# A change to a kernel

A Trainium2 kernel in Tile. Each change is traced through the code before it is run; then its result is given, and at the end why.

## The inputs

From the reference program:

~~~python
D_MODEL = 1024
BATCH = 1
SEQ = 256
DEPTH = 2
MEM_LEN = 256
N_BRANCHES = 4
MIX_WIDTH = D_MODEL // N_BRANCHES
HEAD_DIM = 64
MIX_HEADS = MIX_WIDTH // HEAD_DIM
NSA_CMP_LEN = 32
NSA_CMP_STRIDE = 16
NSA_SLC_LEN = 64
NSA_TOP_N = 8
NSA_WINDOW = 512
Q_BLOCK = 128
FORCE_BONUS = 1e4
N_BUCKETS = 32
MAX_DISTANCE = 128
RET_CHUNK = 128
ROPE_BASE = 10000.0
RET_NORM_EPS = 1e-5
RWKV_DECAY_LORA = 32
RWKV_AAA_LORA = 32
RWKV_GATE_LORA = 64
RWKV_GN_EPS = 64e-5
RWKV_SIZES = (MIX_WIDTH, MIX_WIDTH, MIX_WIDTH, RWKV_DECAY_LORA, RWKV_AAA_LORA, RWKV_GATE_LORA)
RWKV_COLS = sum(RWKV_SIZES)
CONV_WIDTH = 3
XA_HEADS = 4
XA_HEAD_DIM = D_MODEL // XA_HEADS
D_FF = 4 * D_MODEL
IN_SIZES = (MIX_WIDTH, 6 * HEAD_DIM, 3 * MIX_HEADS, 4 * MIX_WIDTH, RWKV_COLS, 3 * MIX_WIDTH, N_BRANCHES * D_MODEL)
IN_COLS = sum(IN_SIZES)
RMS_EPS = 1e-6
NEG_INF = -1e30
DEPTH_2 = 1
D_MIX = D_MODEL
SB_HEAD_DIM = 64
D_SB = D_MIX // 2
SB_HEADS = D_SB // SB_HEAD_DIM
BLOCK_Q = 128
LRU_BLOCKS = 4
def setup_inputs(seed=0):
    out = dict(first_inputs(seed))
    for name, value in second_inputs(seed + 1).items():
        if name != "x":
            out[name + "_2"] = value
    return out
def setup_inputs(seed=0):
    import zlib
    import numpy as np
    out = dict(_drawn_inputs(seed))
    spreads = {}
    factors = {'nsa_cmp_pe': 4.692,
     'ret_norm_g': 5.121,
     'rwkv_w2': 3.081,
     'rwkv_a0': 2.768,
     'rwkv_k_k': 5.525,
     'rwkv_k_a': 4.495,
     'rwkv_ln_g': 5.468,
     'rwkv_ln_b': 5.367,
     'ln_xa_pre': 2.763,
     'ln_xa_post': 2.814,
     'ln_mlp_pre': 2.766,
     'ln_mlp_post': 2.922,
     'q_norm_g_2': 8.0,
     'k_norm_g_2': 6.375,
     'lru_conv_b_2': 6.573,
     'lru_wa_2': 2.692,
     'lru_ba_2': 22.869,
     'lru_bx_2': 8.0,
     'conf_dw_b_2': 5.305,
     'conf_ln_g_2': 4.628,
     'conf_ln_b_2': 64.0,
     'conf_pw_b_2': 6.47,
     'norm2_g_2': 4.125}
    for name, (base, spread) in spreads.items():
        noise = np.random.default_rng([zlib.crc32(name.encode()), seed]).standard_normal(out[name].shape)
        drawn = base * np.exp(spread * noise) if base else spread * noise
        out[name] = jnp.asarray(drawn.astype(out[name].dtype))
    for name, factor in factors.items():
        out[name] = (out[name] * factor).astype(out[name].dtype)
    return out
~~~

## The kernel

This version passes the check below. Parts that the changes do not touch are left out, as marked.

~~~python
import math
from contextlib import ExitStack, contextmanager
import numpy as np
import concourse.bass as bass
import concourse.tile as tile
from concourse import mybir
F32 = mybir.dt.float32
F32R = mybir.dt.float32r
AF = mybir.ActivationFunctionType
ALU = mybir.AluOpType
AX = mybir.AxisListType
PSUM = bass.MemoryType.PSUM
DRAM = bass.MemoryType.DRAM
P = 128
S = 256
D = 1024
KT = D // P
# ... lines 18 to 22 left out
OHW = 384
LATE = 3
# ... lines 25 to 102 left out
    row, col = t[:, None], a[None, :]
# ... lines 104 to 117 left out
    oh = np.zeros((33, OHW))
# ... lines 119 to 128 left out
        oh[b, j] = 1.0
# ... lines 130 to 166 left out
    put("q_norm", np.tile(f["q_norm_g_2"][0], 2)[:, None])
    put("k_norm", np.tile(f["k_norm_g_2"][0], 2)[:, None])
# ... lines 169 to 176 left out
    def fm(w):
        k, c = w.shape
        return w.reshape(k // P, P, c // P, P).transpose(2, 1, 0, 3).reshape(c // P, P, k // P * P)
# ... lines 180 to 192 left out
        vg = w[:, 1164:1676]
# ... lines 194 to 219 left out
    for n, nm in enumerate(("lru_wa_2", "lru_wx_2")):
# ... lines 221 to 236 left out
    for n, nm in (("eg", "exp_w_gate_2"), ("eu", "exp_w_up_2")):
# ... lines 238 to 242 left out
class KB:
    def __init__(self, ctx, tc, A, out, dbg=None):
        self.ctx = ctx
        self.scope = 1
        self.tc, self.nc, self.A, self.out = tc, tc.nc, A, out
        self.dbg = dbg or {}
        self.uid = 0
        self.xsq = self.last = None
        self.acc = 0
# ... lines 252 to 255 left out
        self.cp = tp("cp", 1)
        self.xp = tp("xp", 2)
        self.psp = {"B": tp("psB", 2, space=PSUM)}
        self.dp = tp("dp", 1, space=DRAM)
    def nm(self, s):
        self.uid += 1
        return f"{s}_{self.uid}"
    def dump(self, name, ap):
        if name in self.dbg:
            self.nc.sync.dma_start(self.dbg[name], ap)
    def dump_x(self, name):
# ... lines 267 to 272 stand in the diff
           "m1": (256, 2), "m2": (518, 6), "m4": (1024, 2), "oo": (512, 4), "g1": (256, 3),
           "s2": (512, 6), "s4": (1024, 4), "a2": (384, 9),
           "e1": (256, 1), "e2": (512, 3), "e4": (1024, 3)}
    def t(self, name, n, dt=F32, bufs=2):
        if n <= 64:
            return self.tp_.tile([P, n], dt, tag=name, name=self.nm(name), bufs=bufs)
        if name[0] == "o" and name[1].isdigit():
            c = "oo"
        else:
            c = {"r_": "r", "ns": "n", "xa": "n", "gt": "g"}.get(name[:2], "m") + ("1" if n <= 256 else "2" if n <= 518 else "4")
        if self.scope == 2 and (name[:3] == "lr_" or name in ("cf_u", "cf_v", "cf_s")):
            return self.ep.tile([P, n], dt, tag="e2" if n == 512 else name, name=self.nm(name), bufs=9 if n == 512 else 1)
        if self.scope == 2:
            c = "a2" if name[:3] == "sb_" and n <= 384 else "se"[self.moe_] + c[1]
        w, b = self.CLS[c]
        return self.tp_.tile([P, w], dt, tag=c, name=self.nm(name), bufs=b)[:, :n]
    def ps(self, pool="A", name="ps"):
        if self.scope == 1 and pool == "A":
            pool = "RRRC"[self.acc % 4]
            self.acc += 1
        return self.psp[pool].tile(
            [P, 512], F32, tag="ps" + pool, name=self.nm(name))
    def V(self, name, i=0, n=1):
        o = VEC[name] + i
        return self.vec[:, o:o + n]
    def C(self, name):
        k, o, n = CST[name]
        return self.cst[k][:, o:o + n]
# ... lines 301 to 311 left out
        t = pool.tile([P, 1024], F32, tag=tag, name=self.nm("raw"), bufs=n_)
        dst = t[:, :n]
# ... lines 314 to 317 left out
    def split(self, raw, n, home=None):
# ... lines 319 to 323 left out
            hi = self.hp.tile([P, 1024], F32R, tag="whi", name=self.nm("whi"))
# ... lines 325 to 328 left out
    def weights(self, src, n, home=None):
        return self.split(self.raw(src, n), n, home)
    def mm(self, out, lhsT, rhs, start, stop, **k):
        return self.nc.tensor.matmul(out, lhsT, rhs, start=start, stop=stop, **k)
    def dense_b(self, out, w, x, nk=KT, off=0):
        wh, wl = w
# ... lines 335 to 341 left out
    def dense_a(self, outs, w, x, k, first, last, tiles=(0, 1)):
        wh, wl = w
        xh, xl = x
        for t in tiles:
            sh = xh[:, k * S + t * P: k * S + t * P + P]
            sl = xl[:, k * S + t * P: k * S + t * P + P]
            for (o, wo, n) in outs[t]:
                self.mm(o, sh, wh[:, wo:wo + n], first, False)
                self.mm(o, sh, wl[:, wo:wo + n], False, False)
            for (o, wo, n) in outs[t]:
                self.mm(o, sl, wh[:, wo:wo + n], False, last)
    def dense_a1024(self, src_k, x, nk, name, homes=(None,) * LATE):
        ps = [[self.ps("A", name) for _ in range(2)] for _ in range(2)]
        outs = [[(ps[t][n], n * 512, 512) for n in range(2)] for t in range(2)]
        late = []
        for k in range(nk):
            n = k - nk + len(homes)
            w = self.weights(src_k(k), 1024, homes[n] if n >= 0 else None)
            if n < 0:
                self.dense_a(outs, w, x, k, k == 0, False)
            else:
                late.append((k, w))
        for t in range(2):
            for k, w in late:
                self.dense_a(outs, w, x, k, k == 0, k == nk - 1, (t,))
        return ps
# ... lines 368 to 375 stand in the diff
    def to_fm_part(self, T, xn, gain, name, kp, pool):
        nc = self.nc
        hi, lo = T
        ps = self.ps(pool, name)
        for kk in range(2):
            for t in range(2):
                nc.tensor.transpose(ps[:, kk * S + t * P: kk * S + t * P + P],
                                    xn[t][:, (2 * kp + kk) * P:(2 * kp + kk + 1) * P], self.C("ident"))
        for kk in range(2):
            k = 2 * kp + kk
            src, h = ps[:, kk * S:(kk + 1) * S], hi[:, k * S:(k + 1) * S]
            i1 = nc.scalar.activation(h, src, AF.Copy, scale=self.V(gain, k))
            i2 = nc.vector.scalar_tensor_tensor(lo[:, k * S:(k + 1) * S], src, self.V(gain, k),
                                                h.bitcast(F32), op0=ALU.mult, op1=ALU.subtract)
            if k < AFTER:
                self.last = i1.ins, i2.ins
    def sumsq(self, x, ss, n):
        return self.sumsq_ps(x[:, n * 512:(n + 1) * 512], ss, n)
    def sumsq_ps(self, src, ss, n):
        junk = self.hp.tile([P, 512], mybir.dt.bfloat16, tag="junk", name=self.nm("junk"), bufs=1)
        return self.nc.scalar.activation(junk, src, AF.Square, scale=1.0 / 32.0, accum_out=ss[:, n:n + 1])
    def rstd(self, ss):
        r = ss[:, 0:1]
        self.nc.vector.scalar_tensor_tensor(r, r, 1e-6, ss[:, 1:2], op0=ALU.add, op1=ALU.add)
# ... lines 400 to 411 stand in the diff
                    self.sumsq(x[t], ss, n)
            else:
                ss = sq[t]
            with self.behind(sq is not None and self.last and t == 0):
                r = self.rstd(ss)
            i1 = nc.vector.tensor_scalar(dst[:, :512], x[t][:, :512], r, None, op0=ALU.mult)
            i2 = nc.scalar.activation(dst[:, 512:], x[t][:, 512:], AF.Copy, scale=r)
            xs.append(dst)
        self.last = i1.ins, i2.ins
        return xs
# ... lines 422 to 424 left out
    def postnorm(self, ps, row, x):
        nc = self.nc
        sq = [self.cp.tile([P, 2], F32, tag="xsq", name=self.nm("xsq"), bufs=4) for _ in range(2)]
        self.last = None
        for t in range(2):
            ss = self.cp.tile([P, 2], F32, tag="po_ss", name=self.nm("po_ss"), bufs=4)
            g = []
            for n in range(2):
                i1 = self.sumsq_ps(ps[t][n], ss, n)
                gn = self.hp.tile([P, 512], F32, tag="pj", name=self.nm("pj"), bufs=2)
                i2 = nc.vector.tensor_tensor(gn, ps[t][n], row[:, n * 512:(n + 1) * 512], op=ALU.mult)
                g.append(gn)
            if t:
                self.last = i1.ins, i2.ins
                with self.behind():
                    self.sumsq(x[0], sq[0], 1)
            r = self.rstd(ss)
            for n in range(2):
                xv = x[t][:, n * 512:(n + 1) * 512]
                nc.vector.scalar_tensor_tensor(xv, g[n], r, xv, op0=ALU.mult, op1=ALU.add)
# ... lines 445 to 489 stand in the diff
            with self.tc.issue_after(self.last[0]), self.tc.issue_after(self.last[1]):
                yield
        else:
            yield
    def row(self, src, name):
        t = self.tp_.tile([P, D], F32, tag=name, name=self.nm(name))
        self.nc.sync.dma_start(t, src.unsqueeze(0).to_broadcast([P, D]))
        return t
    def bcast_row(self, src, n, name, bufs=1):
# ... lines 499 to 501 left out
    def psum_scope(self, st, **pools):
        for k, n in pools.items():
            self.psp[k] = st.enter_context(self.tc.tile_pool(name="ps" + k, bufs=n, space=PSUM))
    def setup(self):
        nc, A = self.nc, self.A
# ... lines 507 to 512 left out
    def setup_late(self):
        nc, A = self.nc, self.A
# ... lines 515 to 519 left out
        nc.scalar.activation(tmp, tmp, AF.Exp, scale=-1.0)
# ... lines 521 to 523 left out
        oh = self.t("rb_oh", OHW)
# ... lines 525 to 537 left out
            ps = self.ps("C", "bias")
# ... lines 539 to 552 left out
        nc.vector.tensor_reduce(mu, src, axis=AX.X, op=ALU.add)
# ... lines 554 to 556 left out
        nc.vector.tensor_tensor(d3, src, mu.unsqueeze(2).to_broadcast([P, 8, 64]), op=ALU.subtract)
        sq = self.t(name + "hs_sq", 512, bufs=1)
# ... lines 559 to 562 left out
        nc.vector.tensor_tensor(d3, d3, var.unsqueeze(2).to_broadcast([P, 8, 64]), op=ALU.mult)
# ... lines 564 to 566 left out
        hi = self.t(name + "h", 512, F32R, bufs=1)
        lo = self.t(name + "l", 512, F32R, bufs=1)
        nc.scalar.activation(hi, ps, AF.Copy)
        nc.vector.tensor_tensor(lo, ps, hi.bitcast(F32), op=ALU.subtract)
        return hi, lo
    def to_o(self, y, name):
        ps = self.ps("C", name)
# ... lines 574 to 578 left out
    def b_tiles(self, l, hT, idx, pool="B"):
        ps = None
# ... lines 581 to 596 left out
    def rwkv(self, l):
        nc, A = self.nc, self.A
        tt, stt, ts = nc.vector.tensor_tensor, nc.vector.scalar_tensor_tensor, nc.vector.tensor_scalar
# ... lines 600 to 602 left out
        M = Dt[:, :7 * S].rearrange("p (j s) -> p j s", j=7)
# ... lines 604 to 607 left out
        r, k, v, lo = M[:, 0:2], M[:, 2:4], M[:, 4:6], M[:, 6]
# ... lines 609 to 634 left out
        act(en, c, AF.Exp, scale=-1.0)
        act(ee, ee, AF.Exp)
        kk, sq = self.t("r_kk", 512), self.t("r_sq", 512)
# ... lines 638 to 656 left out
        tt(kk, kk, pr, op=ALU.mult)
# ... lines 658 to 672 left out
        tt(Bt, kk, a, op=ALU.mult)
        tt(Bt, Bt, en, op=ALU.mult)
        tt(Kt, kp, en, op=ALU.mult)
# ... lines 676 to 698 left out
                    nc.tensor.transpose(ps[:, i * S + j * P:i * S + j * P + P], src, self.C("ident"))
# ... lines 700 to 719 left out
        for i in range(2):
# ... lines 721 to 748 left out
            N, X = self.t("r_n", 256), self.t("r_x", 256)
# ... lines 750 to 801 left out
        g8 = lambda x: x.rearrange("p (g e) -> p g e", g=8)
# ... lines 803 to 841 left out
        py = self.ps("R", "py")
# ... lines 843 to 851 left out
        tt(ys, ys, py, op=ALU.add)
        yn = self.head_stats(g8(ys), 8, 64e-5, "r_")
        return yn, bv, g
    def rwkv_out(self, l, yn, bv, g):
        nc = self.nc
        stt = nc.vector.scalar_tensor_tensor
        ps = self.to_o(yn, "o2")
        hi = self.t("o2h", 512, F32R, bufs=1)
        lo = self.t("o2l", 512, F32R, bufs=1)
# ... lines 861 to 868 left out
    def conv(self, l, hT):
# ... lines 870 to 875 left out
        hi, lo = self.t("o3h", 512, F32R), self.t("o3l", 512, F32R)
        for i, v in self.b_tiles(l, hT, range(8, 14)):
# ... lines 878 to 882 left out
            elif n < 4:
                nc.vector.tensor_tensor(u3[:, j, 2:], Cg[:, js], v, op=ALU.mult)
                nc.scalar.activation(Y[:, js], u3[:, j, 0:S], AF.Copy, scale=self.V(f"conv_w{l}", j))
                for q in (1, 2):
                    nc.vector.scalar_tensor_tensor(Y[:, js], u3[:, j, q:q + S], self.V(f"conv_w{l}", 2 * q + j),
                                                   Y[:, js], op0=ALU.mult, op1=ALU.add)
            else:
                nc.vector.tensor_tensor(Y[:, js], Y[:, js], v, op=ALU.mult)
                nc.scalar.activation(hi[:, js], Y[:, js], AF.Copy)
# ... lines 892 to 909 stand in the diff
                    k = 2 * q + kk
                    self.dense_a([[(ps[t], kk * 512, 512)] for t in range(2)], w, hT, k, k == 0, k == 7)
        vr, gr = self.t("rt_v", 512), self.t("rt_g", 512)
        for t in range(2):
            nc.scalar.activation(vr[:, t * S:(t + 1) * S], ps[t][:, :S], AF.Copy)
            nc.vector.tensor_copy(gr[:, t * S:(t + 1) * S], ps[t][:, S:])
        return vr, gr
    def a_small(self, l, hT):
        nc = self.nc
        ps = self.ps("B", "va2")
        ws = [self.weights(self.A["win_a2"][l, q], 560) for q in range(2)]
        for t in range(2):
            o = ps[:, t * S:t * S + 140]
            for k in range(KT):
                w = ws[k // 4]
                sh = hT[0][:, k * S + t * P:k * S + t * P + P]
                sl = hT[1][:, k * S + t * P:k * S + t * P + P]
                wc = slice((k % 4) * 140, (k % 4) * 140 + 140)
# ... lines 928 to 936 left out
        tt = nc.vector.tensor_tensor
# ... lines 938 to 944 left out
                pu = self.ps("C", "rot")
# ... lines 946 to 953 left out
        po = self.ps("C", "reto")
# ... lines 955 to 960 left out
                pas = [self.ps("C", "att") for _ in range(2)]
# ... lines 962 to 977 left out
        nc.scalar.activation(sg, gr, AF.Tanh, scale=0.5)
        nc.vector.scalar_tensor_tensor(sg, sg, 1.0, gr, op0=ALU.add, op1=ALU.mult)
        nc.vector.scalar_tensor_tensor(yn, yn, 0.5, sg, op0=ALU.mult, op1=ALU.mult)
        self.dump(f"ret{l}", yn)
        ps = self.to_o(yn, "o1")
        hi = self.t("o1h", 512, F32R, bufs=1)
        lo = self.t("o1l", 512, F32R, bufs=1)
# ... lines 985 to 991 left out
        nc, A = self.nc, self.A
        tt, ts = nc.vector.tensor_tensor, nc.vector.tensor_scalar
# ... lines 994 to 999 left out
        kk = self.t("ns_kk", 512)
        q = self.t("ns_q", 512)
        lo, hi = slice(0, 64), slice(64, 128)
# ... lines 1003 to 1019 left out
        nc, A = self.nc, self.A
        tt, ts = nc.vector.tensor_tensor, nc.vector.tensor_scalar
        act = nc.scalar.activation
        cw, pe, kc, vc, kk, q = z
        lo, hi = slice(0, 64), slice(64, 128)
# ... lines 1025 to 1028 left out
        X = self.t("ns_xx", 512)
# ... lines 1030 to 1035 left out
        pk = self.ps("C", "cmp")
# ... lines 1037 to 1042 left out
        pv = self.ps("C", "cmpr")
# ... lines 1044 to 1055 left out
        po = self.ps("C", "nso")
# ... lines 1057 to 1071 left out
                ps = self.ps("C", "sc")
# ... lines 1073 to 1087 left out
            pt = self.ps("C", "pct")
            nc.tensor.transpose(pt[:, 0:P], pc, self.C("ident"))
# ... lines 1090 to 1100 left out
                    ps = self.ps("C", "ssw")
# ... lines 1102 to 1117 left out
                    pt = self.ps("C", "ptr")
                    for n in range(nb):
                        nc.tensor.transpose(pt[:, n * P:(n + 1) * P], pp[:, n * P:(n + 1) * P], self.C("ident"))
# ... lines 1121 to 1140 left out
    def merge(self, l, m, hT, o, merged, first, pools="B"):
        nc = self.nc
        for dt in range(8):
# ... lines 1144 to 1149 left out
            T = self.t("gt_T", 256, bufs=3)
# ... lines 1151 to 1157 left out
    def split_fm(self, src, name, scale=1.0, nt=8):
        nc = self.nc
        hi, lo = self.fm(name + "h", F32R), self.fm(name + "l", F32R)
        for k in range(nt):
            s = slice(k * S, (k + 1) * S)
            nc.scalar.activation(hi[:, s], src[:, s], AF.Copy, scale=scale)
# ... lines 1164 to 1174 stand in the diff
                self.setup_late()
        z = self.nsa_in(l, hT)
        vsw = self.a_small(l, hT)
        y2 = self.rwkv(l)
        o0 = self.nsa(l, z, vsw)
# ... lines 1180 to 1186 stand in the diff
        self.merge(l, 0, hT, o0, merged, False)
        self.merge(l, 1, hT, o1, merged, False, "BR")
        o2 = self.rwkv_out(l, *y2)
# ... lines 1190 to 1196 stand in the diff
        self.xsq = self.postnorm(ps, row, self.x)
        self.dump_x(f"xmix{l}")
    def mem(self):
# ... lines 1200 to 1208 stand in the diff
            ps = self.ps("B", "kproj")
            self.dense_b(ps[:, :S], w, mT)
            nc.scalar.activation(K[:, f * S:(f + 1) * S], ps[:, :S], AF.Copy)
        ps = self.dense_a1024(lambda k: A["wv_a"][l, k * P:(k + 1) * P, :], mT, KT, "vproj")
        V = self.fm("V")
        for t in range(2):
            for n in range(2):
                nc.scalar.activation(V[:, t * D + n * 512:t * D + (n + 1) * 512], ps[t][n], AF.Copy)
        return K, V
    def xattn(self, l, K, V):
        nc, A = self.nc, self.A
# ... lines 1220 to 1226 stand in the diff
                o = ps[:, i * S:(i + 1) * S]
                for k in range(2):
# ... lines 1229 to 1231 left out
            nc.vector.tensor_reduce(nm[:, 0:2], ps.rearrange("p (i s) -> p i s", i=2), axis=AX.X, op=ALU.max,
# ... lines 1233 to 1244 left out
            pt = self.ps("C", "xpt")
# ... lines 1246 to 1252 left out
            po = self.ps("C", "xo")
# ... lines 1254 to 1261 left out
        for f in range(8):
            with self.behind(0 < f < 4):
                w = self.weights(A["wq_b"][l, f], 1024)
            ps = self.ps("B", "qproj")
            self.dense_b(ps[:, :S], w, hT)
            act(q[:, f * S:(f + 1) * S], ps[:, :S], AF.Copy, scale=1.0 / 16)
            h = f // 2
            if f % 2 == 0:
                if pp is not None:
                    pT = turned(pp)
            else:
                if pT is not None:
                    values(h - 1, pT)
# ... lines 1275 to 1297 stand in the diff
            return sq
        def second(t, sq):
            ps = self.ps("C", "w1t")
            for f in range(4):
                nc.tensor.transpose(ps[:, f * P:(f + 1) * P], sq[:, f * P:(f + 1) * P], self.C("ident"))
            p3 = ps.rearrange("p (f s) -> p f s", f=4)
            act(h4h[:, :, t], p3, AF.Copy)
            nc.vector.tensor_tensor(h4l[:, :, t], p3, h4h[:, :, t].bitcast(F32), op=ALU.subtract)
        def up(f):
            with self.behind(f < 7):
                w = self.weights(A["w1_b"][l, f - 4], 1024)
            ps = self.ps("B", "w1")
            self.dense_b(ps[:, :S], w, hT)
            m = lambda name, dt=F32: self.tp_.tile([P, S], dt, tag=name, name=self.nm(name), bufs=3)
# ... lines 1312 to 1319 stand in the diff
        homes = "tffff"
        def down(f, h):
            n = f - 32 + len(homes)
            w = self.weights(A["mlp_w2"][l, f * P:(f + 1) * P, :], 1024, homes[n] if n >= 0 else None)
            if n < 0:
# ... lines 1325 to 1331 stand in the diff
        for f in range(4):
            down(f, [x[:, f * S:(f + 1) * S] for x in (h4[:, 0:1024], h4[:, 1024:])])
        for f in range(4, 32):
            hn = up(f + 1) if f < 31 else None
            down(f, h)
            h = hn
# ... lines 1338 to 1398 stand in the diff
        act = nc.scalar.activation
        yb = [self.ps("A", "sby") for _ in range(2)]
        for h in range(8):
            j, b = divmod(h, 2)
            bb = slice(64 * b, 64 * b + 64)
            qh, kh = qT[bb, j * S:(j + 1) * S], kT[bb, j * S:(j + 1) * S]
            pz = self.ps("C", "sbz")
# ... lines 1406 to 1418 left out
            px = self.ps("A", "sbx")
# ... lines 1420 to 1432 left out
    def w2_tiles(self, hT, idx, step=lambda: None):
# ... lines 1434 to 1437 left out
                ps = self.ps("B", "zb")
# ... lines 1439 to 1443 left out
        self.nc.scalar.activation(out, in_, AF.Tanh, scale=0.5, bias=bias)
# ... lines 1445 to 1447 left out
        X = self.t("lr_x", 518)
# ... lines 1449 to 1457 left out
    def lru(self, x3, G, ynorm):
        nc, A = self.nc, self.A
        tt, stt, ts = nc.vector.tensor_tensor, nc.vector.scalar_tensor_tensor, nc.vector.tensor_scalar
# ... lines 1461 to 1464 left out
        tt(Q, Q, G, op=ALU.mult)
        act(Q, Q, AF.Tanh, scale=math.sqrt(2.0 / math.pi))
# ... lines 1467 to 1473 left out
        C = self.t("lr_c", 512)
        R, I = self.t("lr_r", 512), self.t("lr_i", 512)
        pr, pi = self.ps("B", "lrp"), self.ps("B", "lrp")
# ... lines 1477 to 1488 left out
        T = self.t("lr_t", 512)
        act(T, R, AF.Tanh)
        act(R, R, AF.Exp)
        tt(I, I, C, op=ALU.mult)
        act(C, R, AF.Square)
        stt(T, C, 1.0, T, op0=ALU.add, op1=ALU.mult)
        self.last_tanh = act(T, T, AF.Sqrt, scale=-1.0)
        yield
        tt(I, I, T, op=ALU.mult)
# ... lines 1498 to 1500 left out
        stt(T, T, 0.5, Q, op0=ALU.mult, op1=ALU.mult)
        yield
        ps = self.ps("B", "lrT")
# ... lines 1504 to 1512 left out
        nc, A = self.nc, self.A
        tt = nc.vector.tensor_tensor
# ... lines 1515 to 1533 left out
        ps = self.ps("B", "dw")
# ... lines 1535 to 1548 left out
    def conf_tail(self, Y, ynorm):
        nc, A = self.nc, self.A
        tt, stt, ts = nc.vector.tensor_tensor, nc.vector.scalar_tensor_tensor, nc.vector.tensor_scalar
# ... lines 1552 to 1561 left out
        st = self.t("cf_st", 4)
# ... lines 1563 to 1589 left out
        ps = self.ps("B", "cfp")
# ... lines 1591 to 1594 left out
        y = self.t("cf_o", 512)
        tt(y.rearrange("p (t c) -> p t c", t=2), ps.rearrange("p (t c) -> p t c", t=2), rw(2), op=ALU.add)
# ... lines 1597 to 1612 stand in the diff
            ss = self.t("y_ss", 1, bufs=6)
            act(xs[t][:, o:o + w], src, AF.Square, scale=float(w) ** -0.5, accum_out=ss)
            self.rsqrt(ss, ss, 1, 1.0, 1e-6)
            nc.vector.tensor_scalar(xs[t][:, o:o + w], src, ss, None, op0=ALU.mult)
        u3 = self.conformer_in(hT)
        Y = self.t("cf_y", 512)
        conv = self.conf_conv(u3, Y)
        nc.sync.dma_start(self.n2row, A["norm2_row"].unsqueeze(0).to_broadcast([P, D]))
        nc.sync.dma_start(self.router, A["router"])
        x3, G = self.lru_in(hT, lambda: next(conv, None))
        lru = self.lru(x3, G, ynorm)
# ... lines 1624 to 1630 stand in the diff
        return q, k, v, Y, xs, ynorm
    def dense2_out(self, q, k, v, Y, xs, ynorm):
        nc, A = self.nc, self.A
        act = nc.scalar.activation
        with self.tc.issue_after(self.last_tanh.ins):
            pre = nc.scalar.preload_act_table_set("natural_log_exp_and_others")
        wo = lambda k: self.weights(A["w_out"][k * P:(k + 1) * P, :], 1024)
        held = []
        def side():
            tail = self.conf_tail(Y, ynorm)
            for n in range(8):
                next(tail, None)
                if n in EARLY:
                    held.append((4 + len(held), wo(4 + len(held))))
# ... lines 1645 to 1651 stand in the diff
        outs = lambda: [[(po[t][n], n * 512, 512) for n in range(2)] if po[t] else None for t in range(2)]
        for k in (4, 5, 6, 7):
            if k - 4 >= len(held):
                held.append((k, wo(k)))
            self.dense_a(outs(), held[k - 4][1], yT, k, k == 4, False, (0,))
        for t in range(2):
            ynorm(t, ya[t], 0, 512)
        for kp in (0, 1):
            self.to_fm_part(yT, xs, "out_norm", "yT", kp, "C")
# ... lines 1661 to 1668 left out
        for t in range(2):
            self.dump(f"y2_{t}", xs[t])
            ss = self.cp.tile([P, 2], F32, tag="xsq", name=self.nm("xsq"), bufs=4)
            for n in range(2):
                xv = self.x[t][:, n * 512:(n + 1) * 512]
# ... lines 1674 to 1687 left out
    def route(self):
# ... lines 1689 to 1742 left out
        M = self.m("r_M", 64, F32R)
# ... lines 1744 to 1815 left out
    def experts(self, x=None):
# ... lines 1817 to 1826 left out
        def gather(g, PD):
            P3 = PD.rearrange("p (i c) -> p i c", i=2)
            XG = self.fm("XG")
# ... lines 1830 to 1870 left out
        def gated(ps):
            T = self.m("GU", 512)
# ... lines 1873 to 1908 left out
        for p in range(17):
# ... lines 1910 to 1919 left out
            if not last:
# ... lines 1921 to 1926 left out
                T = gated(ps)
# ... lines 1928 to 1957 left out
    def layer(self, l, pool, pre):
        with ExitStack() as st:
            self.tp_ = pool(st, f"mix{l}")
            mT, memT = self.mix(l, *pre)
            self.mix_out(l, mT)
        with ExitStack() as st:
            self.tp_ = pool(st, f"xat{l}")
            K, V = self.kv(l, memT)
            pre = self.xattn(l, K, V)
        with ExitStack() as st:
            self.tp_ = pool(st, f"mlp{l}")
# ... lines 1969 to 1979 stand in the diff
            pool = lambda st, name: st.enter_context(tc.tile_pool(name=name, bufs=1, reuse_waits="tile"))
# ... lines 1981 to 2007 stand in the diff
                self.moe_ = 1
                self.tp_ = pool("tp3")
                self.fp = pool("fp3", 4)
                wp4 = pool("wp4", NRAW4)
                self.raws += [(wp3, "raw3", NRAW3), (wp4, "raw4", NRAW4), (self.wp, "rown", 1), (self.xp, "x", 2)]
                self.rawi = 0
                self.moe()
_OUTS = [((S, D), "float32")]
def kernel(**inputs):
# ... lines 2017 to 2021 left out
    for name, a in packed.items():
        arrays[f"in_{name}_dram"] = a
        aps[name] = nc.dram_tensor(f"in_{name}_dram", a.shape, mybir.dt.from_np(a.dtype), kind="ExternalInput").ap()
    out = nc.dram_tensor("out_0_dram", (S, D), F32, kind="ExternalOutput").ap()
    with tile.TileContext(nc) as tc, ExitStack() as ctx:
        KB(ctx, tc, aps, out).run()
    r = _run(nc, [arrays], core_ids=[0])
    return r.results[0]["out_0_dram"].reshape(1, S, D)
~~~

## The check

Each version is built for the chip and then run in the instruction-level simulator with its race detector on. The run must end, and the outputs must be finite and agree with the reference within bounds. A version can fail by a data race, a semaphore race, a deadlock, NaN or inf, wrong values, a read of memory that it has not written, or a refusal by the build. The simulator fills memory that was never written with NaN and refuses most reads of bytes that still belong to an earlier tile. Tile gives a tile its slot at its first write; tiles of one tag take their slots in the order in which the code first writes them, while other ready work may be reordered; a deadlock over slots is found when the kernel is built.

## Change 1, to the kernel above

~~~diff
--- before.py
+++ after.py
@@ -267,6 +267,8 @@
         if name in self.dbg:
             for t in range(2):
                 self.nc.sync.dma_start(self.dbg[name][:, t], self.x[t])
+    def hT(self):
+        return [self.hp.tile([P, 2048], F32R, tag="hT", name=self.nm("hT" + q), bufs=2) for q in "hl"]
     def fm(self, name, dt=F32):
         return self.fp.tile([P, 2048], dt, tag="fm", name=self.nm(name))
     CLS = {"r1": (256, 10), "r2": (512, 6), "r4": (1024, 3), "n1": (256, 7), "n2": (512, 8),
@@ -368,8 +370,8 @@
     def rsqrt(self, out, in_, n, scale, eps):
         self.nc.vector.tensor_scalar(out, in_, scale, eps, op0=ALU.mult, op1=ALU.add)
         self.nc.gpsimd.tensor_tensor(out, out, self.C("nhalf")[:, :n], op=ALU.pow)
-    def to_fm(self, xn, gain, name):
-        T = self.fm(name + "h", F32R), self.fm(name + "l", F32R)
+    def to_fm(self, xn, gain, name, T=None):
+        T = T or self.hT()
         for kp in range(4):
             self.to_fm_part(T, xn, gain, name, kp, "C")
         return T
@@ -400,12 +402,17 @@
         self.nc.gpsimd.tensor_tensor(r, r, self.C("nhalf")[:, :1], op=ALU.pow)
         return r
     def prenorm(self, x, gain, name, sq=None):
-        return self.to_fm(self.scaled(x, self.fm(name + "n"), sq), gain, name)
+        if sq is None:
+            xn = self.fm(name + "n").rearrange("p (t d) -> p t d", t=2)
+            xn = [xn[:, t] for t in range(2)]
+        else:
+            xn = [self.tp_.tile([P, D], F32, tag="xn", name=self.nm("xn"), bufs=2) for _ in range(2)]
+        return self.to_fm(self.scaled(x, xn, sq), gain, name)
     def scaled(self, x, xn, sq=None):
         nc = self.nc
         xs = []
         for t in range(2):
-            dst = xn[:, t * D:(t + 1) * D]
+            dst = xn[t]
             if sq is None:
                 ss = self.cp.tile([P, 2], F32, tag="xsq", name=self.nm("xsq"), bufs=4)
                 for n in range(2):
@@ -445,45 +452,66 @@
                 if n == 0 or t:
                     self.sumsq(x[t], sq[t], n)
         return sq
-    def post_t(self, ps, row, x, t):
-        nc = self.nc
-        sq = self.cp.tile([P, 2], F32, tag="xsq", name=self.nm("xsq"), bufs=4)
+    def post_a(self, ps, row):
         ss = self.cp.tile([P, 2], F32, tag="po_ss", name=self.nm("po_ss"), bufs=4)
         g = []
         for n in range(2):
             self.sumsq_ps(ps[n], ss, n)
             gn = self.hp.tile([P, 512], F32, tag="pj", name=self.nm("pj"), bufs=2)
-            nc.vector.tensor_tensor(gn, ps[n], row[:, n * 512:(n + 1) * 512], op=ALU.mult)
+            self.nc.vector.tensor_tensor(gn, ps[n], row[:, n * 512:(n + 1) * 512], op=ALU.mult)
             g.append(gn)
+        return ss, g
+    def post_b(self, x, ss, g):
+        sq = self.cp.tile([P, 2], F32, tag="xsq", name=self.nm("xsq"), bufs=4)
         r = self.rstd(ss)
         for n in range(2):
-            xv = x[t][:, n * 512:(n + 1) * 512]
-            nc.vector.scalar_tensor_tensor(xv, g[n], r, xv, op0=ALU.mult, op1=ALU.add)
-            self.sumsq(x[t], sq, n)
+            xv = x[:, n * 512:(n + 1) * 512]
+            self.nc.vector.scalar_tensor_tensor(xv, g[n], r, xv, op0=ALU.mult, op1=ALU.add)
+            self.sumsq(x, sq, n)
         return sq
-    def pre_t(self, x, sq, gain, xn, T, t):
-        nc = self.nc
+    def pre_a(self, x, sq, gain):
         r = self.rstd(sq)
-        hi, lo = (y.rearrange("p (k t s) -> p k t s", k=KT, t=2) for y in T)
+        xn = self.tp_.tile([P, D], F32, tag="xn", name=self.nm("xn"), bufs=2)
         for n in range(2):
             ns = slice(n * 512, (n + 1) * 512)
-            nc.vector.scalar_tensor_tensor(xn[:, ns], x[t][:, ns], r, gain[:, ns], op0=ALU.mult, op1=ALU.mult)
-            ps = self.ps("C", "xT")
-            for k in range(4):
-                nc.tensor.transpose(ps[:, k * P:(k + 1) * P], xn[:, n * 512 + k * P:n * 512 + (k + 1) * P],
-                                    self.C("ident"))
-            p3 = ps.rearrange("p (k s) -> p k s", k=4)
-            h = hi[:, 4 * n:4 * n + 4, t]
-            i1 = nc.scalar.activation(h, p3, AF.Copy)
-            i2 = nc.vector.tensor_tensor(lo[:, 4 * n:4 * n + 4, t], p3, h.bitcast(F32), op=ALU.subtract)
+            self.nc.vector.scalar_tensor_tensor(xn[:, ns], x[:, ns], r, gain[:, ns], op0=ALU.mult, op1=ALU.mult)
+        return xn
+    def pre_b(self, xn, T, t, n, keep):
+        hi, lo = (y.rearrange("p (k t s) -> p k t s", k=KT, t=2)[:, 4 * n:4 * n + 4, t] for y in T)
+        ps = self.ps("C", "xT")
+        for k in range(4):
+            m = self.nc.tensor.transpose(ps[:, k * P:(k + 1) * P], xn[:, n * 512 + k * P:n * 512 + (k + 1) * P],
+                                         self.C("ident"))
+            if keep or k:
+                self.tc.keep_in_program_order(m)
+        p3 = ps.rearrange("p (k s) -> p k s", k=4)
+        i1 = self.nc.scalar.activation(hi, p3, AF.Copy)
+        i2 = self.nc.vector.tensor_tensor(lo, p3, hi.bitcast(F32), op=ALU.subtract)
         self.last = i1.ins, i2.ins
-    def turnover(self, ps, row, x, gain, name):
-        T = self.fm(name + "h", F32R), self.fm(name + "l", F32R)
-        for t in range(2):
-            sq = self.post_t(ps[t], row, x, t)
-            xn = self.tp_.tile([P, D], F32, tag="xn", name=self.nm("xn"), bufs=2)
-            self.pre_t(x, sq, gain, xn, T, t)
-        return T
+    def turnover(self, ps, row, x, gain, ws):
+        T = self.hT()
+        z = [self.ps("B", "first") for _ in range(2)]
+        def unit(t, qs):
+            for q in qs:
+                for kk in range(2):
+                    k = 2 * q + kk
+                    (wh, wl), (sh, sl) = ws[q], (y[:, k * S + t * P:k * S + t * P + P] for y in T)
+                    wc = slice(kk * 512, (kk + 1) * 512)
+                    for a, b in ((sh, wh), (sh, wl), (sl, wh)):
+                        m = self.mm(z[t], a, b[:, wc], a is sh and b is wh and k == 0, a is sl and k == KT - 1)
+                        self.tc.keep_in_program_order(m)
+        a0 = self.post_a(ps[0], row)
+        xn = self.pre_a(x[0], self.post_b(x[0], *a0), gain)
+        a1 = self.post_a(ps[1], row)
+        for n in range(2):
+            self.pre_b(xn, T, 0, n, n)
+        unit(0, (0, 1, 2))
+        xn = self.pre_a(x[1], self.post_b(x[1], *a1), gain)
+        self.pre_b(xn, T, 1, 0, True)
+        unit(0, (3,))
+        self.pre_b(xn, T, 1, 1, True)
+        unit(1, range(4))
+        return T, z
     @contextmanager
     def behind(self, on=True):
         if on:
@@ -892,18 +920,10 @@
                 nc.vector.tensor_tensor(lo[:, js], Y[:, js], hi[:, js].bitcast(F32), op=ALU.subtract)
         self.dump(f"conv{l}", Y)
         return hi, lo
-    def a_unit(self, ws, hT, ps, t):
-        for q in range(4):
-            for kk in range(2):
-                k = 2 * q + kk
-                self.dense_a([[(ps, kk * 512, 512)]] * 2, ws[q], hT, k, k == 0, k == 7, (t,))
-    def a_proj(self, l, hT, ws=None):
+    def a_proj(self, l, hT, ps=None):
         nc = self.nc
-        ps = [self.ps("C", "vg") for _ in range(2)]
-        if ws:
-            for t in range(2):
-                self.a_unit(ws, hT, ps[t], t)
-        else:
+        if ps is None:
+            ps = [self.ps("C", "vg") for _ in range(2)]
             for q in range(4):
                 w = self.weights(self.A["win_a"][l, q], 1024)
                 for kk in range(2):
@@ -1164,11 +1184,11 @@
             nc.vector.scalar_tensor_tensor(lo[:, s], src[:, s], scale, hi[:, s].bitcast(F32),
                                            op0=ALU.mult, op1=ALU.subtract)
         return hi, lo
-    def mix(self, l, hT=None, ws=None):
-        if hT is None:
+    def mix(self, l, hT=None, first=None):
+        if first is None:
             hT = self.prenorm(self.x, f"ln_mix_pre{l}", "h", self.xsq)
         else:
-            vr, gr = self.a_proj(l, hT, ws)
+            vr, gr = self.a_proj(l, hT, first)
         self.rwkv_in(l, hT)
         if l == 0:
             with self.behind():
@@ -1180,7 +1200,7 @@
         o3 = self.conv(l, hT)
         merged = self.fm("merged")
         self.merge(l, 3, hT, o3, merged, True)
-        if ws is None:
+        if first is None:
             vr, gr = self.a_proj(l, hT)
         o1 = self.retention(l, hT, vr, gr)
         mem = self.mem()
@@ -1190,7 +1210,7 @@
         self.merge(l, 2, hT, o2, merged, False, "BR")
         self.dump(f"merged{l}", merged)
         mT = self.split_fm(merged, "mg", 0.5)
-        return mT, self.to_fm(mem, f"ln_mem{l}", "m")
+        return mT, mem
     def mix_out(self, l, mT):
         row = self.bcast_row(self.A["posts"][l, 0], D, "post", bufs=2)
         ps = self.dense_a1024(lambda k: self.A["w_mix_out"][l, k * P:(k + 1) * P, :], mT, KT, "mo")
@@ -1200,9 +1220,12 @@
         mem = self.fm("mem")
         m3 = mem.rearrange("p (t d) -> p t d", t=2)
         self.nc.sync.dma_start(m3, self.A["mem"].rearrange("(t p) d -> p t d", p=P))
-        return self.scaled([m3[:, t] for t in range(2)], mem)
-    def kv(self, l, mT):
+        return self.scaled([m3[:, t] for t in range(2)], [m3[:, t] for t in range(2)])
+    def xo(self):
+        return [self.tp_.tile([P, 2048], F32R, tag="xo", name=self.nm("xo" + q), bufs=2) for q in "hl"]
+    def kv(self, l, mem):
         nc, A = self.nc, self.A
+        mT = self.to_fm(mem, f"ln_mem{l}", "m", self.xo())
         K = self.fm("K")
         for f in range(8):
             w = self.weights(A["wk_b"][l, f], 1024)
@@ -1220,7 +1243,7 @@
         act = nc.scalar.activation
         hT = self.prenorm(self.x, f"ln_xa_pre{l}", "xh", self.xsq)
         q = self.fm("xq")
-        oh, ol = self.fm("xoh", F32R), self.fm("xol", F32R)
+        oh, ol = self.xo()
         def scores(h):
             ps = self.ps("C", "xs")
             for i in range(2):
@@ -1275,23 +1298,19 @@
                 pp = scores(h)
         values(3, turned(pp))
         row, gain = self.row(A["posts"][l, 1], "post"), self.row(A["pres"][2 * l], "gain")
-        ps = self.dense_a1024(lambda k: A["xa_wo"][l, k * P:(k + 1) * P, :], (oh, ol), KT, "wo", "ffttt")
+        ps = self.dense_a1024(lambda k: A["xa_wo"][l, k * P:(k + 1) * P, :], (oh, ol), KT, "wo", "fffft")
         ws = [self.weights(A["w1_a"][l, q], 1024) for q in range(4)]
-        hT = self.turnover(ps, row, self.x, gain, "mh")
-        self.dump_x(f"xxa{l}")
-        return hT, ws
-    def mlp(self, l, hT, ws):
+        return self.turnover(ps, row, self.x, gain, ws)
+    def mlp(self, l, hT, z):
         nc, A = self.nc, self.A
         act = nc.scalar.activation
         stt = nc.vector.scalar_tensor_tensor
         row = self.row(A["posts"][l, 2], "post")
-        gain = None if l else self.row(A["pres"][1], "gain")
+        gain = self.row(A["pres"][1 + 2 * l], "gain")
         acc = [[self.ps("A", "w2") for _ in range(2)] for _ in range(2)]
         h4 = self.fm("h4", F32R)
         h4h, h4l = (h4[:, n * 1024:(n + 1) * 1024].rearrange("p (f t s) -> p f t s", f=4, t=2) for n in range(2))
-        def first(t):
-            ps = self.ps("B", "w1a")
-            self.a_unit(ws, hT, ps, t)
+        def first(ps):
             sq = self.tp_.tile([P, 512], F32, tag="ml_z", name=self.nm("ml_z"), bufs=2)
             nc.vector.tensor_scalar(sq, ps, 0.0, None, op0=ALU.max)
             act(sq, sq, AF.Square)
@@ -1312,8 +1331,9 @@
             sq, hi, lo = m("ml_s"), m("ml_h", F32R), m("ml_l", F32R)
             nc.vector.tensor_scalar(sq, ps[:, :S], 0.0, None, op0=ALU.max)
             act(sq, sq, AF.Square)
-            act(hi, sq, AF.Copy)
-            nc.vector.tensor_tensor(lo, sq, hi.bitcast(F32), op=ALU.subtract)
+            i1 = act(hi, sq, AF.Copy)
+            i2 = nc.vector.tensor_tensor(lo, sq, hi.bitcast(F32), op=ALU.subtract)
+            self.hidden = i1.ins, i2.ins
             return hi, lo
         outs = [[(acc[t][n], n * 512, 512) for n in range(2)] for t in range(2)]
         late = []
@@ -1325,7 +1345,7 @@
                 self.dense_a(outs, w, h, 0, f == 0, False)
             else:
                 late.append((f, w, h))
-        s0, s1 = first(0), first(1)
+        s0, s1 = first(z[0]), first(z[1])
         second(0, s0)
         h = up(4)
         second(1, s1)
@@ -1338,61 +1358,54 @@
         for t in range(2):
             for f, w, h in late:
                 self.dense_a(outs, w, h, 0, False, f == 31, (t,))
-        if l == 0:
-            ws = [self.weights(A["win_a"][1, q], 1024) for q in range(4)]
-            return self.turnover(acc, row, self.x, gain, "h"), ws
-        self.xsq = [self.post_t(acc[t], row, self.x, t) for t in range(2)]
-        self.dump_x(f"xmlp{l}")
+        with self.tc.issue_after(self.hidden[0]), self.tc.issue_after(self.hidden[1]):
+            ws = [self.sb_weights(0, q) if l else self.weights(A["win_a"][1, q], 1024) for q in range(4)]
+        return self.turnover(acc, row, self.x, gain, ws)
     def sb_weights(self, g, c):
         src = self.A["w2_a"][2 * c * P:(2 * c + 2) * P, g * 512:(g + 1) * 512].rearrange("(k p) c -> p k c", p=P)
         return self.weights(src, 1024)
-    def sb_first(self, hT, ws):
-        ps = [self.ps("A", "qkv") for _ in range(2)]
-        for t in range(2):
-            self.a_unit(ws, hT, ps[t], t)
-        return ps
-    def sb_qkv(self, hT, step, first):
-        nc, A = self.nc, self.A
+    def sb_heads(self, g, ps, qkn):
+        nc = self.nc
         tt = nc.vector.tensor_tensor
         act = nc.scalar.activation
-        qkn = self.fm("qkn")
+        ss = self.t("sb_ss", 16)
+        g8 = lambda x: x.rearrange("p (g e) -> p g e", g=8)
+        for t in range(2):
+            sq = self.t("sb_sq", 512)
+            act(sq, ps[t], AF.Square)
+            nc.vector.tensor_reduce(ss[:, 8 * t:8 * t + 8], g8(sq), axis=AX.X, op=ALU.add)
+        self.rsqrt(ss, ss, 16, 1.0 / 64, 1e-6)
+        for t in range(2):
+            dst = qkn[:, (2 * g + t) * 512:(2 * g + t + 1) * 512]
+            tt(g8(dst), g8(ps[t]), ss[:, 8 * t:8 * t + 8].unsqueeze(2).to_broadcast([P, 8, 64]), op=ALU.mult)
+        gain = self.V("k_norm")
+        if g == 0:
+            gain = self.t("qg", 1)
+            nc.vector.tensor_scalar(gain, self.V("q_norm"), 0.125, None, op0=ALU.mult)
+        T = self.t("qkT", 1024)
+        for jp in range(2):
+            ps = self.ps("C", "sbT")
+            for jj in range(2):
+                for t in range(2):
+                    o = (2 * g + t) * 512 + (2 * jp + jj) * P
+                    nc.tensor.transpose(ps[:, jj * S + t * P:jj * S + t * P + P], qkn[:, o:o + P], self.C("ident"))
+            act(T[:, jp * 512:(jp + 1) * 512], ps, AF.Copy, scale=gain)
+        return T
+    def sb_kv(self, hT, step, qkn):
         V2 = self.t("v2", 1024)
-        qg = self.t("qg", 1)
-        nc.vector.tensor_scalar(qg, self.V("q_norm"), 0.125, None, op0=ALU.mult)
-        qk = {}
-        for g in range(3):
-            ps = [self.ps("A", "qkv") for _ in range(2)] if g else first
+        for g in (1, 2):
+            ps = [self.ps("A", "qkv") for _ in range(2)]
             for c in range(4):
-                if g:
-                    w = self.sb_weights(g, c)
-                    for kk in range(2):
-                        k = 2 * c + kk
-                        self.dense_a([[(ps[t], kk * 512, 512)] for t in range(2)], w, hT, k, k == 0, k == 7)
-                step()
-            if g == 2:
-                for t in range(2):
-                    act(V2[:, t * 512:(t + 1) * 512], ps[t], AF.Copy)
-                continue
-            ss = self.t("sb_ss", 16)
-            g8 = lambda x: x.rearrange("p (g e) -> p g e", g=8)
-            for t in range(2):
-                sq = self.t("sb_sq", 512)
-                act(sq, ps[t], AF.Square)
-                nc.vector.tensor_reduce(ss[:, 8 * t:8 * t + 8], g8(sq), axis=AX.X, op=ALU.add)
-            self.rsqrt(ss, ss, 16, 1.0 / 64, 1e-6)
-            for t in range(2):
-                dst = qkn[:, (2 * g + t) * 512:(2 * g + t + 1) * 512]
-                tt(g8(dst), g8(ps[t]), ss[:, 8 * t:8 * t + 8].unsqueeze(2).to_broadcast([P, 8, 64]), op=ALU.mult)
-            T = self.t("qkT", 1024)
-            for jp in range(2):
-                ps = self.ps("C", "sbT")
-                for jj in range(2):
-                    for t in range(2):
-                        o = (2 * g + t) * 512 + (2 * jp + jj) * P
-                        nc.tensor.transpose(ps[:, jj * S + t * P:jj * S + t * P + P], qkn[:, o:o + P], self.C("ident"))
-                act(T[:, jp * 512:(jp + 1) * 512], ps, AF.Copy, scale=qg if g == 0 else self.V("k_norm"))
-            qk[g] = T
-        return qk[0], qk[1], V2
+                w = self.sb_weights(g, c)
+                for kk in range(2):
+                    k = 2 * c + kk
+                    self.dense_a([[(ps[t], kk * 512, 512)] for t in range(2)], w, hT, k, k == 0, k == 7)
+                    step()
+            if g == 1:
+                kT = self.sb_heads(1, ps, qkn)
+        for t in range(2):
+            self.nc.scalar.activation(V2[:, t * 512:(t + 1) * 512], ps[t], AF.Copy)
+        return kT, V2
     def sb_attention(self, qT, kT, V2, side):
         nc = self.nc
         tt, stt = nc.vector.tensor_tensor, nc.vector.scalar_tensor_tensor
@@ -1597,16 +1610,11 @@
         yield
         for t in range(2):
             ynorm(t, y[:, t * S:(t + 1) * S], 768, 256)
-    def dense2_in(self):
+    def dense2_in(self, hT, first):
         nc, A = self.nc, self.A
         act = nc.scalar.activation
-        gain = self.row(A["pres"][3], "gain")
-        ws = [self.sb_weights(0, c) for c in range(4)]
-        hT = self.fm("h2h", F32R), self.fm("h2l", F32R)
-        xn = self.fm("h2n")
-        for t in range(2):
-            self.pre_t(self.x, self.xsq[t], gain, xn[:, t * D:(t + 1) * D], hT, t)
-        first = self.sb_first(hT, ws)
+        qkn = self.fm("qkn")
+        q = self.sb_heads(0, first, qkn)
         yn = self.fm("yn")
         xs = [yn[:, 0:D], yn[:, D:]]
         def ynorm(t, src, o, w):
@@ -1624,7 +1632,7 @@
         def step():
             next(lru, None)
             next(conv, None)
-        q, k, v = self.sb_qkv(hT, step, first)
+        k, v = self.sb_kv(hT, step, qkn)
         for g in (lru, conv):
             for _ in g:
                 pass
@@ -1645,7 +1653,7 @@
                 yield
         with self.tc.issue_after(pre.ins):
             ya = self.sb_attention(q, k, v, side())
-        yT = self.fm("yTh", F32R), self.fm("yTl", F32R)
+        yT = self.hT()
         for kp in (2, 3):
             self.to_fm_part(yT, xs, "out_norm", "yT", kp, "B")
         po = [[self.ps("B", "wout") for _ in range(2)], None]
@@ -1969,11 +1977,12 @@
             return self.mlp(l, *pre)
     def run(self):
         tc = self.tc
+        dense = ExitStack()
+        self.hp = dense.enter_context(tc.tile_pool(name="hp", bufs=4))
         with ExitStack() as st:
             self.wp = st.enter_context(tc.tile_pool(name="wp", bufs=3))
             self.raws = [(self.wp, "raw", 3)]
-            self.hp = st.enter_context(tc.tile_pool(name="hp", bufs=4))
-            self.fp = st.enter_context(tc.tile_pool(name="fp", bufs=6))
+            self.fp = st.enter_context(tc.tile_pool(name="fp", bufs=4))
             self.kp = st.enter_context(tc.tile_pool(name="kp", bufs=1))
             self.psum_scope(st, R=3, C=3)
             self.setup()
@@ -1981,27 +1990,27 @@
             pre = ()
             for l in range(DEPTH):
                 pre = self.layer(l, pool, pre)
-        self.second()
-    def second(self, moe=True):
+        self.second(dense, pre)
+    def second(self, dense, pre, moe=True):
         tc = self.tc
         with ExitStack() as st:
             pool = lambda name, bufs=1, s=st, **k: s.enter_context(
                 tc.tile_pool(name=name, bufs=bufs, reuse_waits="tile", **k))
             self.scope = 2
-            self.psum_scope(st, A=4, C=2)
+            for k, n in dict(A=4, C=2).items():
+                self.psp[k] = pool("ps" + k, n, space=PSUM)
             self.wp = pool("wp2", side="right")
             self.raws, self.rawi = [(self.wp, "raw", NRAW2)], 0
             self.load_cst("f", self.wp)
             self.n2row = self.wp.tile([P, D], F32, tag="rown", name="n2row", bufs=1)
             self.router = self.wp.tile([P, 288], F32, tag="router", name="router", bufs=1)
-            with ExitStack() as ds:
+            with dense as ds:
                 self.tp_ = pool("tp2", s=ds)
-                self.fp = pool("fp2", 4, s=ds)
-                self.hp = pool("hp2", 4, s=ds)
+                self.fp = pool("fp2", 2, s=ds)
                 self.load_cst("c", self.tp_)
                 with ExitStack() as es:
                     self.ep = pool("ep", s=es, side="right")
-                    v = self.dense2_in()
+                    v = self.dense2_in(*pre)
                 wp3 = pool("wp3", NRAW3, side="right")
                 self.dense2_out(*v)
             if moe:
~~~

### Trace

1. Hunks in order.
- `hT()` makes two [P,2048] F32R tiles, tag `hT`, bufs 2, in `hp`; `to_fm` takes an optional `T`.
- `prenorm` gives `scaled` a list. With `sq` that list is two `xn` tiles in `tp_`.
- `post_t`/`pre_t` split into `post_a`, `post_b`, `pre_a`, `pre_b`. `turnover` also runs the next projection into two B banks, with `keep_in_program_order`.
- `a_unit` goes, and `a_proj` takes finished PSUM.
- `mix` returns scaled `mem`. `kv` transposes it into `xo` tiles, and xattn's `oh, ol` use the same tag.
- The `wo` homes go from "ffttt" to "fffft".
- `mlp` takes `z`, records `self.hidden`, and always turns over.
- `sb_qkv` splits into `sb_heads` and `sb_kv`, with 16 steps instead of 12.
- `yT` uses `hT()`.
- `hp` opens once in `dense`. `fp` goes 6 to 4 and `fp2` goes 4 to 2. Scope 2 PSUM pools get `reuse_waits`.

2. Do four `fm` slots suffice in scope 1? In `mix` the two hT tiles left `fm`, and so did the two slots. At the tail the printed tiles are `merged`, `mem`, `mgh`, `mgl`: exactly four. Then `K`, `V`, `xq` come while `mem` lives until kv's `to_fm`. `K` takes a slot freed by `merged` (after `split_fm`), and `V` and `xq` take those of `mgh` and `mgl` after `mix_out`. Nothing among those releases waits on K, V or xq. The rwkv allocations are left out, but they had four slots beside h and still have four.

3. Can the `wo` homes block? Late k are 3..7. If "f" is an `fm` tile, k=3..6 need four slots. They come from mem, K, V and xq, whose last readers (`to_fm` in kv, `scores(3)`, `values(3)`) need no `wo` weight. In mlp, "tffff" puts f=28..31 in `fm`, where `h4` is the only other user and is last read by `down(3)`. The split body is left out. No cycle shows.

4. Does the `hT` tag, with two slots, allow the overlaps? In xattn's turnover the old pair is last read by `qproj` f=7. In mlp it is last read by `up(31)`. In dense2 the old pair is last read by the input projections, before `yT`. Each new pair is written only after data that depends on those reads, or may simply wait for them. The mem transposes get a pair of their own; `T = T or self.hT()` receives `self.xo()` there, a non-empty list. `oh, ol` follow mT in `xo`, and mT is fully read by the K and V projections.

5. PSUM in turnover. `ps("A")` goes through "RRRC", four per `dense_a1024` and four in `acc`, so a turnover holds R,R and R,C. C has three banks, leaving two for `pre_b` even before `post_a(ps[1])`. B has two banks and `z` takes both. Earlier B tiles (`qproj`, `w1`) are done on the same data path. In mlp, `first(z[0])` and `first(z[1])` precede `up(4)`, the next B user. In layer 1 `a_proj` precedes `rwkv_in`. In dense2 `sb_heads(0, first, ...)` precedes `conformer_in`. No third B tile is needed before z is read.

6. The matmul group by hand, t=0. q=0,kk=0: k=0, (sh,wh) has start true, the next two false. q=1,kk=1: k=3, columns 512:1024 of `ws[1]`, no flag. q=3,kk=1: k=7, only (sl,wh) stops. That is 24 matmuls into one bank. Transposes for t=1 fall between q=2 and q=3 but go to C banks, so the has_written bits of z[0] stay as they are; the Trainium skill's PSUM page limits a clear to the written bank. Units 0..2 read k=0..5, and both halves for t=0 were written first. `unit(1, range(4))` follows both t=1 halves. Operands are F32R pairs in SBUF, 512 columns, one bank: legal.

7. Does the kept order deadlock? The kept instructions stand in code order. In that order: pj 0,1 are written, read by `post_b`, then pj 2,3; xn has two tiles; po_ss has four. `ws` needs four whi tiles, written before the turnover, and four were live before as well. Each slot is released by an instruction earlier in code. `pre_b(..., 0, 0, keep=0)` leaves only its first transpose free. The body of `keep_in_program_order` is not printed; by its name it adds PE order only.

8. `issue_after(self.hidden[...])`: is `hidden` set and earlier? `up(31)` sets it last, before the ws loads. The splits go behind it on ACT and DVE, and `up(31)` needs none of ws. `self.last` now comes from kv's `to_fm` when the xattn `rstd` is placed behind it; that is also earlier in code, hence no cycle.

9. Values. The layout `(k t s)` in `pre_b` matches `k*S + t*P` in `unit`. Gain `pres[1+2*l]` gives 1 and 3, and 3 is what `dense2_in` read. `sb_weights(0,q)` has k=2q,2q+1 side by side, matching `wc`. `post_b` updates x before `pre_a` reads it, and Tile orders those. Mem is scaled in place after its square sums, same bytes and indices.

10. Scope 2. `fp2` holds `qkn` and `yn`: two, and no third printed `fm` in the dense part. The g=0 heads come first, using s4 for one `qkT`; then k and v2 make three of four. Steps: g=1 gets eight before its heads, as before (4+4), so the lru/conv alternation on B is unchanged. Sixteen calls are harmless through `next(..., None)`. In the omitted lru_in and conformer_in, an s4 need above three would matter; none shows.

11. Pool nesting. Left side: hp, then wp, fp and the rest close; later tp2, fp2 and hp close through `dense`. ep closes on the right before wp3. That is LIFO. PSUM: B 2 + R3 + C3 = 8, then B 2 + A4 + C2 = 8, with z in B surviving. Space: scope 2 moves 16 KiB from fp2 to hT, adds pj (4 KiB) and drops the gain row (4 KiB): even. Scope 1 moves 16 KiB likewise. The xat pool adds xo (16 KiB) and uses two "t" homes fewer; whether that saves space is in omitted lines. The mlp pool for l=1 equals that for l=0.

12. Weighing. No fault follows from printed lines. Remaining doubts are xat space and hidden s4 use. The riskiest new access is z, crossing from the scope 1 turnover into `sb_heads`. It is closed by `z = [self.ps("B", "first") ...]`, as psB is opened outside both scopes. The forecast is a pass.

Verdict before the run: it passes the check (chance of passing: 83 in 100).

### Result

The version passed the check.

## Why change 1 passed

A near version deadlocked:

~~~text
DeadlockException: Deadlock detected!
Tile raw_2471_14521 (needed by I-14522, InstDMACopy from kernel.py::318) is waiting for a slot of tag 'x' of pool 'xp' (bufs=2); all of that tag's slots are held by x0_84, x1_85.
Tile zb_2187_13046 (needed by I-13047, InstMatmult from kernel.py::334) is waiting for a slot of tag 'psB' of pool 'psB' (bufs=2); all of that tag's slots are held by first_2157_12882, first_2158_12883.
Tile whi_2204_13180 (needed by I-13182, InstActivation from kernel.py::328) is waiting for a slot of tag 'whi' of pool 'hp' (bufs=4); all of that tag's slots are held by whi_2185_13042, whi_2189_13074, whi_2192_13105, whi_2197_13140.
[cut]
~~~

From that version to this one (the hunks that bear on the fault; one other is left out):

~~~diff
--- before.py
+++ after.py
@@ -1365,46 +1365,46 @@
         src = self.A["w2_a"][2 * c * P:(2 * c + 2) * P, g * 512:(g + 1) * 512].rearrange("(k p) c -> p k c", p=P)
         return self.weights(src, 1024)
-    def sb_qkv(self, hT, step, first):
-        nc, A = self.nc, self.A
+    def sb_heads(self, g, ps, qkn):
+        nc = self.nc
         tt = nc.vector.tensor_tensor
         act = nc.scalar.activation
-        qkn = self.fm("qkn")
+        ss = self.t("sb_ss", 16)
+        g8 = lambda x: x.rearrange("p (g e) -> p g e", g=8)
+        for t in range(2):
+            sq = self.t("sb_sq", 512)
+            act(sq, ps[t], AF.Square)
+            nc.vector.tensor_reduce(ss[:, 8 * t:8 * t + 8], g8(sq), axis=AX.X, op=ALU.add)
+        self.rsqrt(ss, ss, 16, 1.0 / 64, 1e-6)
+        for t in range(2):
+            dst = qkn[:, (2 * g + t) * 512:(2 * g + t + 1) * 512]
+            tt(g8(dst), g8(ps[t]), ss[:, 8 * t:8 * t + 8].unsqueeze(2).to_broadcast([P, 8, 64]), op=ALU.mult)
+        gain = self.V("k_norm")
+        if g == 0:
+            gain = self.t("qg", 1)
+            nc.vector.tensor_scalar(gain, self.V("q_norm"), 0.125, None, op0=ALU.mult)
+        T = self.t("qkT", 1024)
+        for jp in range(2):
+            ps = self.ps("C", "sbT")
+            for jj in range(2):
+                for t in range(2):
+                    o = (2 * g + t) * 512 + (2 * jp + jj) * P
+                    nc.tensor.transpose(ps[:, jj * S + t * P:jj * S + t * P + P], qkn[:, o:o + P], self.C("ident"))
+            act(T[:, jp * 512:(jp + 1) * 512], ps, AF.Copy, scale=gain)
+        return T
+    def sb_kv(self, hT, step, qkn):
         V2 = self.t("v2", 1024)
-        qg = self.t("qg", 1)
-        nc.vector.tensor_scalar(qg, self.V("q_norm"), 0.125, None, op0=ALU.mult)
-        qk = {}
-        for g in range(3):
-            ps = [self.ps("A", "qkv") for _ in range(2)] if g else first
+        for g in (1, 2):
+            ps = [self.ps("A", "qkv") for _ in range(2)]
             for c in range(4):
-                if g:
-                    w = self.sb_weights(g, c)
-                    for kk in range(2):
-                        k = 2 * c + kk
-                        self.dense_a([[(ps[t], kk * 512, 512)] for t in range(2)], w, hT, k, k == 0, k == 7)
-                step()
-            if g == 2:
-                for t in range(2):
-                    act(V2[:, t * 512:(t + 1) * 512], ps[t], AF.Copy)
-                continue
-            ss = self.t("sb_ss", 16)
-            g8 = lambda x: x.rearrange("p (g e) -> p g e", g=8)
-            for t in range(2):
-                sq = self.t("sb_sq", 512)
-                act(sq, ps[t], AF.Square)
-                nc.vector.tensor_reduce(ss[:, 8 * t:8 * t + 8], g8(sq), axis=AX.X, op=ALU.add)
-            self.rsqrt(ss, ss, 16, 1.0 / 64, 1e-6)
-            for t in range(2):
-                dst = qkn[:, (2 * g + t) * 512:(2 * g + t + 1) * 512]
-                tt(g8(dst), g8(ps[t]), ss[:, 8 * t:8 * t + 8].unsqueeze(2).to_broadcast([P, 8, 64]), op=ALU.mult)
-            T = self.t("qkT", 1024)
-            for jp in range(2):
-                ps = self.ps("C", "sbT")
-                for jj in range(2):
-                    for t in range(2):
-                        o = (2 * g + t) * 512 + (2 * jp + jj) * P
-                        nc.tensor.transpose(ps[:, jj * S + t * P:jj * S + t * P + P], qkn[:, o:o + P], self.C("ident"))
-                act(T[:, jp * 512:(jp + 1) * 512], ps, AF.Copy, scale=qg if g == 0 else self.V("k_norm"))
-            qk[g] = T
-        return qk[0], qk[1], V2
+                w = self.sb_weights(g, c)
+                for kk in range(2):
+                    k = 2 * c + kk
+                    self.dense_a([[(ps[t], kk * 512, 512)] for t in range(2)], w, hT, k, k == 0, k == 7)
+                    step()
+            if g == 1:
+                kT = self.sb_heads(1, ps, qkn)
+        for t in range(2):
+            self.nc.scalar.activation(V2[:, t * 512:(t + 1) * 512], ps[t], AF.Copy)
+        return kT, V2
     def sb_attention(self, qT, kT, V2, side):
         nc = self.nc
@@ -1614,4 +1614,6 @@
         nc, A = self.nc, self.A
         act = nc.scalar.activation
+        qkn = self.fm("qkn")
+        q = self.sb_heads(0, first, qkn)
         yn = self.fm("yn")
         xs = [yn[:, 0:D], yn[:, D:]]
@@ -1631,5 +1633,5 @@
             next(lru, None)
             next(conv, None)
-        q, k, v = self.sb_qkv(hT, step, first)
+        k, v = self.sb_kv(hT, step, qkn)
         for g in (lru, conv):
             for _ in g:
~~~

The tightest place is `z = [self.ps("B", "first") for _ in range(2)]`. From the turnover on, these tiles hold both slots of `psB`, and the dense part draws its own tiles from that tag: `ps = self.ps("B", "zb")`, `"dw"`, `"lrp"`. Tiles of a tag are first written in code order, which is the stated Tile rule, and here a slot that `first` holds returns only after its last reader.

What keeps it right is `q = self.sb_heads(0, first, qkn)`, placed before `self.conformer_in(hT)`. It reads `first` through `act(sq, ps[t], AF.Square)` and the normalising `tt`, and needs only psC and SBUF slots, so both banks are free before the first `zb`.

The near version read `first` only in `sb_qkv`, called after `conformer_in`, `conf_conv` and `lru_in`. Its message says `zb` waits for `psB`, "held by first_2157_12882, first_2158_12883". Why the readers could not simply be scheduled ahead is likely tag order: `sb_sq` (512) appears to share class `s2` with `cf_y`, which comes earlier in code and is filled only by the convolution, itself a psB user. The wait on `whi` is likely the weights piled up behind the blocked matmul; the `raw` tile waits for slots that `x0_84` and `x1_85` hold, likely the residual that the blocked dense part has still to read. No program was built, so nothing reaches a chip.

The trace in hindsight. Step 5 decided it: it takes B's two banks as full with `z`, and names `sb_heads(0, first, ...)` before `conformer_in` as the line that empties them. It does not follow what the readers themselves need (`sb_sq` and `qkn` slots), which is likely what held the near version. 

Steps 2, 3, 10 and 11 rested on left-out lines (rwkv tiles, the split's homes, `lru_in`, the xat pool's size), and step 7 guessed `keep_in_program_order` from its name. The pass settles for this build that the slots suffice, that the space fits and that the kept order makes no cycle.

To carry over. When PSUM tiles filled in one phase are read in the next and occupy every slot of their tag, check that their last reader, and the slots that reader needs, come in code before the next tile of that tag.
